# A change to a kernel

A Trainium2 kernel in raw Bass. Each change is traced through the code before it is run; then its result is given, and at the end why.

## The inputs

From the reference program:

~~~python
D_MODEL = 1024
BATCH = 1
SEQ = 512
DEPTH = 1
MEM_LEN = 256
HEAD_DIM = 64
ATTN_WIDTH = D_MODEL // 2
N_Q_HEADS = ATTN_WIDTH // HEAD_DIM
N_KV_HEADS = N_Q_HEADS // 4
Q_PER_KV = N_Q_HEADS // N_KV_HEADS
WINDOW = 128
BLOCK = 128
CONV_CH = D_MODEL // 4
CONV_WIDTH = 31
MEM_WIDTH = D_MODEL // 4
N_MEM_HEADS = MEM_WIDTH // HEAD_DIM
MIX_WIDTH = ATTN_WIDTH + CONV_CH + MEM_WIDTH
ROPE_THETA = 500000.0
ROPE_DIM = HEAD_DIM // 4
D_FF = 256 * math.ceil(8 * D_MODEL / 3 / 256)
EPS = 1e-6
Q_COLS = N_Q_HEADS * HEAD_DIM
KV_COLS = N_KV_HEADS * HEAD_DIM
GLU_COLS = 2 * CONV_CH
MQ_COLS = N_MEM_HEADS * HEAD_DIM
IN_COLS = Q_COLS + 2 * KV_COLS + GLU_COLS + MQ_COLS
SPLITS = [Q_COLS, Q_COLS + KV_COLS, Q_COLS + 2 * KV_COLS, Q_COLS + 2 * KV_COLS + GLU_COLS]
DEPTH_2 = 2
N_MIXERS = 2
N_HEADS = 16
N_KV_HEADS_2 = 4
GROUP = N_HEADS // N_KV_HEADS_2
IDX_HEADS = 8
IDX_DIM = 64
TOPK_MAX = 256
Q_BLOCK = 128
ROPE_THETA_2 = 10000.0
CONV_WIDTH_2 = 3
NORM_EPS = 1e-6
def setup_inputs(seed=0):
    out = dict(first_inputs(seed))
    for name, value in second_inputs(seed + 1).items():
        if name != "x":
            out[name + "_2"] = value
    return out
def setup_inputs(seed=0):
    import zlib
    import numpy as np
    out = dict(_drawn_inputs(seed))
    spreads = {}
    factors = {'g_q': 7.972,
     'g_k': 7.877,
     'sinks': 64.0,
     'b_dw': 3.859,
     'g_conv_ln': 2.918,
     'b_conv_ln': 8.0,
     'g_mem': 8.0,
     'g_mq': 8.0,
     'g_mk': 8.0,
     'norm1_g_2': 4.602,
     'norm2_g_2': 7.299,
     'attn_q_norm_g_2': 8.0,
     'attn_k_norm_g_2': 8.0,
     'idx_k_ln_g_2': 8.0,
     'idx_k_ln_b_2': 8.0}
    for name, (base, spread) in spreads.items():
        noise = np.random.default_rng([zlib.crc32(name.encode()), seed]).standard_normal(out[name].shape)
        drawn = base * np.exp(spread * noise) if base else spread * noise
        out[name] = __import__('jax').numpy.asarray(drawn.astype(out[name].dtype))
    for name, factor in factors.items():
        out[name] = (out[name] * factor).astype(out[name].dtype)
    return out
~~~

## The kernel

This version passes the check below. Parts that the changes do not touch are left out, as marked.

~~~python
from contextlib import ExitStack
import math
import numpy as np
import concourse.bass as bass
from concourse import mybir
ALU = mybir.AluOpType
ACT = mybir.ActivationFunctionType
F32 = mybir.dt.float32
F32R = mybir.dt.float32r
BF16 = mybir.dt.bfloat16
I32 = mybir.dt.int32
AX_X = mybir.AxisListType.X
P = 128
T = 512
D = 1024
KC = D // P
FF = 2816
FC = FF // P
M = 256
TT = T // P
MT = M // P
HD = 64
HV = HD + 1
RING = 4
LEAD = 3
WT = KC * P
DOWN_CUTS = (0, 6, 12, 17, 22)
UP_JOBS = 2 * FC
DOWN_JOBS = 4 * KC
ADA_ROWS = 2 * 6 * KC
ADA_AT = {
# ... lines 32 to 84 left out
def build(nc, A, out):
    ctx = ExitStack()
    with ctx:
# ... lines 88 to 96 left out
        w_raw = keep("w_raw", RING * WT)
        w_hi = keep("w_hi", RING * WT, F32R)
        w_lo = keep("w_lo", RING * WT, F32R)
        tmp = keep("tmp", 4 * T)
        ssum = keep("ssum", T)
        ada_raw = keep("ada_raw", 4 * T)
        gate_room = keep("gate_room", T)
# ... lines 104 to 107 left out
        hid_hi, hid_lo = stage_memory([("hid_hi", FC * T, F32R), ("hid_lo", FC * T, F32R)])
# ... lines 109 to 128 left out
        hid_below, hid_whole = stage_memory([("hid_below", FC * T, F32), ("hid_whole", FC * T, F32)])
        _, t_hi_up, t_lo_up = stage_memory([("under_t_up", (FC + 6) * T, F32), ("t_hi_up", 8 * T, F32R), ("t_lo_up", 8 * T, F32R)])
        _, t_sum_below, h_below = stage_memory([("under_below", 10 * T, F32), ("t_sum_below", 4 * T, F32), ("h_below", KC * T, F32)])
        _, t_sum, h_whole = stage_memory([("under_sums", (FC + 10) * T, F32), ("t_sum", 4 * T, F32), ("h_whole", KC * T, F32)])
# ... lines 133 to 160 left out
        def bank(n):
            return ps[:, n * T:(n + 1) * T]
        def chunk(t, k, width=T):
            return t[:, k * width:(k + 1) * width]
# ... lines 165 to 167 left out
        def f32(ap):
            return ap.bitcast(F32)
# ... lines 170 to 177 left out
        first_job, at = {}, 0
# ... lines 179 to 191 left out
        w_hi_done = sem("w_hi_done")
        w_lo_done = sem("w_lo_done")
        job_done = sem("job_done")
        silu_done = sem("silu_done")
        hid_done = sem("hid_done")
        hid_hi_done = sem("hid_hi_done")
        hid_lo_done = sem("hid_lo_done")
# ... lines 199 to 210 left out
        gate_scaled = sem("gate_scaled")
        up_scaled = sem("up_scaled")
# ... lines 213 to 215 left out
        h_lo_done = sem("h_lo_done")
# ... lines 217 to 230 left out
        t_sum_done = sem("t_sum_done")
        t_hi_done = sem("t_hi_done")
        t_lo_done = sem("t_lo_done")
        shift_gap_done = sem("shift_gap_done")
# ... lines 235 to 243 left out
        RAW = {n: first_job[stage] for n, stage in enumerate(("ffn0", "mixA", "ffn1", "mixB", "ffn2", "mixC", "ffn3"))}
        RAW_PAIRS = {n: 2 if n == 0 else 1 for n in RAW}
# ... lines 246 to 262 left out
        def shift_out(n, s):
            return shifted[:, 2 * (n - 3) + s:2 * (n - 3) + s + 1]
# ... lines 265 to 416 left out
        TAB = ["ang", "turns", "whole", "r1p", "r1", "r2p", "r2", "r3p", "r3", "clamp"]
        d_conv = Marks(sem("d_conv"), [(t, c) for c in range(2) for t in range(CONV_A)])
        d_misc = Marks(sem("d_misc"),
                       ["geff0", "g0_scaled", "a0_scaled", "onesA", "ident16A", "mask16A", "mem_rstd"] +
                       [("mem", k) for k in range(KC)] +
                       ["qinvA", "qscA", "qnsA", "ctr0", "ctr1", "conv_sqs", "conv_rstd", "conv_n0", "conv_n1", "geff1", "geff2", "shift3", "ki_scaled", "wi_scaled", "onesB", "ident16B", "mask16B", "ki_ctr", "ki_g",
                        "qinvB", "qscB", "qnsB", "shift4", "geff3", "shift5", "c_scaled", "z_scaled", "shift6"])
# ... lines 424 to 446 left out
        def after(eng, marks, key):
            eng.wait_ge(marks.sem, marks.value[key])
        def after_nth(eng, marks, n):
            if n >= 0:
# ... lines 451 to 459 stand in the diff
        def down_width(s, by_parts, ends):
            q = s + LEAD
            if ends and q >= 8:
                return WT
            part = q // 2 if by_parts and q < 8 else q % 4
            return (DOWN_CUTS[part + 1] - DOWN_CUTS[part]) * P
# ... lines 466 to 472 stand in the diff
            return at + (HW if name in ("A12", "S4", "A22") else 0)
        def raw_half(n, u, which):
# ... lines 475 to 490 left out
        def kept_part(u, name):
# ... lines 492 to 495 left out
            return tmp[:, at:at + HT]
        def sum_room(n):
            return chunk(tmp, 3)
# ... lines 499 to 512 stand in the diff
            def load(first, i, step, src):
                slot, width = first % RING, src.shape[-1]
                sp.wait_ge(w_lo_done, i * step + (first + 1))
                sp.dma_start(w_raw[:, slot * WT:slot * WT + width], src).then_inc(w_in[slot], 16)
            def tile_of(w, n):
                return A[w][bass.ds(n, 1), :, :].rearrange("a p n -> (a p) n")
            def up_tile(n, i, s):
                load(first_job[f"ffn{n}"] + s, i, 4, tile_of(f"{('gate', 'up')[s % 2]}{n}", i * 2 + s // 2))
            def ffn(n):
                J = first_job[f"ffn{n}"]
                if n:
                    for s in range(4):
                        up_tile(n, 0, s)
# ... lines 526 to 535 stand in the diff
                             .rearrange("a p n -> (a p) n"))
            def project(stage, count):
                J = first_job[stage]
                with sp.Fori(0, count // 4) as i:
                    for s in range(4):
                        load(J + s, i, 4, tile_of(WEIGHTS[stage], i * 4 + s))
            sp.dma_start(cols[:, :], A["cols"]).then_inc(consts_in, 16)
            for k in range(KC):
                if k < 2:
                    up_tile(0, 0, k)
                sp.dma_start(chunk(x, k), A["x"][k]).then_inc(x_in[k], 16)
# ... lines 547 to 593 left out
        def _(pool):
# ... lines 595 to 630 left out
            def tables(which, positions, freq, turn):
                pool.wait_ge(hid_done, (turn - 1) * FC + 12)
# ... lines 633 to 635 left out
                pool.dma_start(tab_one.bitcast(I32), A[positions]).then_inc(pos_in, 16)
                pool.wait_ge(pos_in, 16 * turn)
                def did(step):
# ... lines 639 to 646 stand in the diff
                stands("ang")
                pool.tensor_scalar(tab_two, tab_one, 1.0 / TWO_PI, ROUNDER, ALU.mult, ALU.add).then_inc(did("turns"), 1)
                stands("turns")
                pool.tensor_scalar(tab_two, tab_two, ROUNDER, None, ALU.subtract).then_inc(did("whole"), 1)
                for part, step, before in ((PI_A, "r1", "whole"), (PI_B, "r2", "r1"), (PI_C, "r3", "r2")):
                    stands(before)
                    pool.tensor_scalar(tab_sin, tab_two, part, None, ALU.mult).then_inc(did(step + "p"), 1)
                    stands(step + "p")
                    pool.tensor_tensor(tab_one, tab_one, tab_sin, ALU.subtract).then_inc(did(step), 1)
# ... lines 656 to 717 left out
        def _(pe):
# ... lines 719 to 756 left out
            def first_two(js, n, pairs=1):
                hi, lo = raw_halves(n)
                for pair in range(pairs):
                    last = pair == pairs - 1
# ... lines 761 to 777 left out
            def ffn(n):
                J = first_job[f"ffn{n}"]
                N = 2 * n
                hid_hi, hid_lo, _, t_hi, t_lo, _, _ = places(n)
                def up(i, first=False, normed_first=None):
                    if first:
                        first_two(J, N, RAW_PAIRS.get(N, 1))
                    if normed_first == 0:
                        pe.wait_ge(hid_done, i * 2 + (n * FC + 1))
                        take(J + 1, i)
                        for k in range(KC):
                            pe.wait_ge(h_lo_done, N * KC + k + 1)
                            for s in range(2):
                                mm = product(None, bank(s), [(weights(J + s, k), moving(k))], k == 0, k == KC - 1)
                                if k == KC - 1:
                                    mm.then_inc(job_done, 1)
                    for s in range(2 * RAW_PAIRS.get(N, 1) if first else 2 if normed_first == 0 else 0, 4):
                        if s % 2 == 0:
                            pe.wait_ge(hid_done, i * 2 + (n * FC + s // 2 + 1))
                        take(J + s, i)
                        ready = (lambda k: pe.wait_ge(h_lo_done, N * KC + k + 1)) if s == normed_first else None
                        product(ready, bank(s), [(weights(J + s, k), moving(k)) for k in range(KC)], True, True)\
                            .then_inc(job_done, 1)
# ... lines 801 to 811 left out
                                      t_lo[:, k * WT + f * HT:k * WT + (f + 1) * HT])
# ... lines 813 to 819 stand in the diff
                    pe.wait_ge(first_lo_done, i * 2 + (m + 1))
                    half_product(a, "A11", h_moving(0, 0), True, False).then_inc(part_done, 1)
# ... lines 822 to 834 left out
                def down(i, by_parts=False):
                    for s in range(8):
                        tile, part = (s % 2, s // 2) if by_parts else (s // 4, s % 4)
                        js = J + UP_JOBS + s
                        if by_parts and s == 0:
                            pe.wait_ge(hid_done, n * FC + FC - 2 + 3)
                        pe.wait_ge(hid_lo_done, n * FC + DOWN_CUTS[part + 1] + 2)
                        if part == 0:
                            pe.wait_ge(x_done, i * 2 + (8 * (2 * n + 1) + tile - 1))
                        take(js, i, 8)
                        c0, c1 = DOWN_CUTS[part], DOWN_CUTS[part + 1]
                        product(None, bank(4 + tile),
                                [(weights(js, c - c0), (chunk(hid_hi, c), chunk(hid_lo, c))) for c in range(c0, c1)],
                                part == 0, part == 3).then_inc(job_done, 1)
# ... lines 849 to 865 stand in the diff
                with pe.Fori(0, KC // 4) as i:
# ... lines 867 to 926 left out
            def turn_tile(tiles, m):
# ... lines 928 to 932 left out
                rows, blocks = (8 if t == "wi" else P), (MT if t[:2] == "mv" else TT)
# ... lines 934 to 1004 left out
            def pair_score(pair, q_of, k_of, ident, mask):
# ... lines 1006 to 1009 left out
                for half in range(2):
                    rows = slice(half * HD, (half + 1) * HD)
# ... lines 1012 to 1146 left out
            def index_pair(pair):
# ... lines 1148 to 1153 left out
                for half, (b, h) in enumerate(pair):
                    n = (b + 1) * P
                    rows = slice(half * HD, (half + 1) * HD)
# ... lines 1157 to 1221 left out
        def _(act):
# ... lines 1223 to 1228 left out
            def lead(first, i=0, step=4):
                if first + LEAD < JOBS or step > 4:
                    split(first + LEAD, i, step)
# ... lines 1232 to 1239 left out
            def norm(n, shift):
# ... lines 1241 to 1252 left out
                for k in range(KC):
# ... lines 1254 to 1260 left out
                    if n == 0 and k == 1:
                        act.wait_ge(gate_scaled, 1)
                        act.activation(gate_room[:, :], gate_room[:, :], ACT.Silu).then_inc(silu_done, 1)
            def tables(which, sign):
# ... lines 1265 to 1268 left out
                act.activation(tab_cos, tab_two, ACT.Sin, bias=tiny[:, 1:2], scale=-1.0)\
                    .then_inc(a_misc.at((which, "cos")), 1)
            def ffn(n, shift, next_gain=None):
# ... lines 1272 to 1309 stand in the diff
                def gate_silu(u):
                    act.wait_ge(job_done, unit_job(n, u) + 1 + RING)
# ... lines 1312 to 1322 stand in the diff
                    at = half_of(n, "A11")
                    act.activation(w_hi[:, at:at + WT], w_raw[:, (unit_job(n, u) % RING) * WT:(unit_job(n, u) % RING + 1) * WT],
# ... lines 1325 to 1331 stand in the diff
                    at = half_of(n, "S3")
                    act.activation(w_hi[:, at:at + HW], sum_room(n), ACT.Copy).then_inc(third_hi_done, 1)
                def second_high_of(u, i, which):
                    act.wait_ge(w_sum_done, i * 8 + (4 * nth_unit(n, u) + W_SUM[("S4", "S1")[which]]))
                    act.wait_ge(job_done, i * 4 + (unit_job(n, u - 1) + 1 + which + RING))
                    at, slot = half_of(n, ("S2", "S1")[which]), (unit_job(n, u) + which) % RING
                    act.activation(w_hi[:, at:at + WT], w_raw[:, slot * WT:(slot + 1) * WT], ACT.Copy).then_inc(w_hi_done, 1)
                def keep_part(i, u, name):
                    m = nth_unit(n, u)
                    act.wait_ge(part_done, i * 10 + (5 * m + PART[name]))
                    if name == "A11":
                        act.wait_ge(hid_done, i * 2 + (n * FC + u + 1))
                    if name == "S1":
                        act.wait_ge(hid_done, i * 2 + (n * FC + u + 2))
# ... lines 1346 to 1352 stand in the diff
                        for f in range(3):
                            hidden_high(f)
                        early_down(0)
                    else:
                        first_high_of(v, i, e)
# ... lines 1358 to 1372 left out
                    act.activation(gate_sum(u), gate_sum(u), ACT.Silu).then_inc(silu_done, 1)
                    if not last:
                        second_high_of(v, i, 1)
                def early_down(s):
# ... lines 1377 to 1381 left out
                    else:
                        act.wait_ge(job_done, job + 1)
# ... lines 1384 to 1410 stand in the diff
                            split(J + UP_JOBS + s + LEAD, i, 8, down_width(s, by_parts, ends))
                        if first and s == 2 and n < 2:
                            tables(("tabA", "tabB")[n], col(("sign_a", "sign_b")[n]))
                        if first and s == 3 and n == 0:
                            act.wait_ge(c_in, 16)
                            act.activation(c_over, c_over, ACT.Silu).then_inc(c_ready, 1)
                        if by_parts and s < 4:
                            if s == 0:
                                act.wait_ge(job_done, J + UP_JOBS + RING)
                            for u in range(6 + 4 * s, 10 + 4 * s):
                                hidden_high(u)
                        if by_parts and n < 3 and s >= 6:
                            square_x(2 * n + 1, s - 6, s - 6)
                            raw_high(s - 6, next_gain)
# ... lines 1425 to 1440 stand in the diff
                else:
                    down(0, False, by_parts=True)
                    with act.Fori(1, KC // 2 - 1) as i:
                        down(i, False)
                    down(KC // 2 - 1, True)
# ... lines 1446 to 1486 left out
            def query_std(which, count):
                mine = [QUERIES[which == "B"].index(t) for t in TURNED_SQUARES if t[1] == which]
                first, last = 2 * TT * mine[0], 2 * TT * (mine[-1] + 1)
# ... lines 1490 to 1502 left out
            def exp_pair(pair, p, width, qsc):
# ... lines 1504 to 1507 left out
                for half in range(2):
                    at = (2 * (X % 2) + half) * width
                    act.activation(p[:, at:at + n], scores_of(pair, n)[:, half, :], ACT.Exp,
                                   bias=small2(1, pair)[:, half:half + 1], scale=qsc[:, q + half:q + half + 1])\
# ... lines 1512 to 1697 left out
        def _(dve):
# ... lines 1699 to 1703 left out
            def lead(first, i=0, step=4):
                if first + LEAD < JOBS or step > 4:
                    split(first + LEAD, i, step)
# ... lines 1707 to 1736 left out
            def norm(n, gain, shift):
# ... lines 1738 to 1747 left out
                rstd, ring = bank(6), 3
                if n == 0:
                    ring = 2
                    dve.tensor_copy(ssum[:, :], rstd).then_inc(rstd_kept, 1)
                    dve.wait_ge(rstd_kept, 1)
                    dve.wait_ge(job_done, 2 + RING)
                    dve.tensor_tensor(gate_room[:, :], bank(0), ssum[:, :], ALU.mult).then_inc(gate_scaled, 1)
                    dve.tensor_tensor(chunk(tmp, 2), bank(1), ssum[:, :], ALU.mult).then_inc(up_scaled, 1)
                for k in range(KC + 1):
                    if k < KC:
                        if k >= ring:
                            dve.wait_ge(h_lo_done, KC * n + k - ring + 1)
                        dve.scalar_tensor_tensor(fresh(n, k, ring), chunk(x, k), gain[:, k:k + 1], rstd,
                                                 ALU.mult, ALU.mult).then_inc(normed, 1)
# ... lines 1762 to 1768 stand in the diff
                                                 f32(chunk(h_hi, k - 1)), ALU.add, ALU.subtract)\
                            .then_inc(h_lo_done, 1)
                if n:
                    dve.tensor_copy(ssum[:, :], rstd).then_inc(rstd_kept, 1)
                    dve.wait_ge(rstd_kept, n + 1)
                if n in SHIFTED:
                    after(dve, p_misc, f"shift{n}")
                    for s in range(2):
                        width = shift_sum(n, s).shape[-1]
# ... lines 1778 to 1787 stand in the diff
                                         col(g, 0, KC), ALU.add, ALU.mult).then_inc(d_misc.at(f"geff{n}"), 1)
            def ada_row(stage, r):
# ... lines 1790 to 1797 left out
                dve.tensor_tensor_reduce(ada_tile[slot], ada_tile[slot], c_row(stage), 1.0, col("ada_b", to), ALU.mult, ALU.add,
                                         modc[:, to:to + 1]).then_inc(ada_done, 1)
            def ffn(n, gain, shift, gates, next_gain=None):
# ... lines 1801 to 1854 stand in the diff
                    dve.wait_ge(t_sum_done, first + 1)
                    dve.scalar_tensor_tensor(t_room(t_sum, k, 1), far[:, high], up_shift, t_room(t_sum, k, 0),
                                             ALU.add, ALU.subtract).then_inc(t_sum_done, 1)
                    dve.wait_ge(t_sum_done, first + 3)
# ... lines 1859 to 1865 stand in the diff
                    raw_arrived(dve, n, u, i, 0)
                    raw_arrived(dve, n, u, i, 1)
                    if nth_unit(n, u):
                        dve.wait_ge(third_lo_done, i * 2 + nth_unit(n, u))
                    dve.tensor_tensor(sum_room(n), raw_half(n, u, 0), raw_half(n, u, 2), ALU.add).then_inc(w_sum_done, 1)
                def first_sum(u, i):
                    dve.wait_ge(w_sum_done, i * 8 + (4 * nth_unit(n, u) + W_SUM["S3"]))
                    dve.tensor_tensor(raw_half(n, u, 2), raw_half(n, u, 2), raw_half(n, u, 3), ALU.add).then_inc(w_sum_done, 1)
                def second_sum(u, i):
                    dve.wait_ge(first_lo_done, i * 2 + (nth_unit(n, u) + 1))
                    dve.wait_ge(w_sum_done, i * 8 + (4 * nth_unit(n, u) + W_SUM["S1"]))
                    dve.tensor_tensor(raw_half(n, u, 0), raw_half(n, u, 0), raw_half(n, u, 2), ALU.add).then_inc(w_sum_done, 1)
                def fourth_sum(u, i):
                    dve.wait_ge(w_sum_done, i * 8 + (4 * nth_unit(n, u) + W_SUM["S2"]))
                    dve.tensor_tensor(raw_half(n, u, 1), raw_half(n, u, 1), raw_half(n, u, 0), ALU.add).then_inc(w_sum_done, 1)
                def first_low_of(u, i):
                    at, slot = half_of(n, "A11"), unit_job(n, u) % RING
                    dve.wait_ge(first_hi_done, i * 2 + (nth_unit(n, u) + 1))
                    dve.tensor_tensor(w_lo[:, at:at + WT], chunk(w_raw, slot, WT), f32(w_hi[:, at:at + WT]),
                                      ALU.subtract).then_inc(first_lo_done, 1)
                def third_low_of(u, i):
                    at = half_of(n, "S3")
                    dve.wait_ge(third_hi_done, i * 2 + (nth_unit(n, u) + 1))
                    dve.tensor_tensor(w_lo[:, at:at + HW], sum_room(n), f32(w_hi[:, at:at + HW]),
                                      ALU.subtract).then_inc(third_lo_done, 1)
                def second_low_of(u, i, which):
                    at, slot = half_of(n, ("S2", "S1")[which]), (unit_job(n, u) + which) % RING
                    dve.wait_ge(w_hi_done, i * 4 + (unit_job(n, u) + which + 1))
# ... lines 1894 to 1911 stand in the diff
                def up_and_gate(u):
                    dve.wait_ge(job_done, unit_job(n, u) + 2 + RING)
                    dve.wait_ge(silu_done, n * FC + u + 1)
                    dve.tensor_tensor(chunk(hid_whole, u), chunk(tmp, u % 2), bank(2 * (u % 2) + 1), ALU.mult)                        .then_inc(hid_done, 1)
                def whole_low(u):
# ... lines 1917 to 1923 stand in the diff
                            whole_low(f)
                        split(J + UP_JOBS, width=down_width(0 - LEAD, True, False))
# ... lines 1926 to 1934 left out
                    dve.tensor_tensor(unit_bank(u, "e"), kept_part(u, "S3"), kept_part(u, "S1"), ALU.add).then_inc(up_sum_done, 1)
# ... lines 1936 to 1941 left out
                    dve.tensor_tensor(both, both, gate_banks(u), ALU.add).then_inc(gate_sum_done, 1)
# ... lines 1943 to 1947 left out
                    dve.wait_ge(silu_done, i * 2 + (n * FC + u + 1))
                    dve.wait_ge(up_sum_done, i * 2 + (m + 1))
                    dve.scalar_tensor_tensor(hid_whole[:, bass.ds(i * (2 * T) + u * T, T)].rearrange("p (h t) -> p h t", h=2),
                                             up_banks(u), -1.0, both, ALU.mult, ALU.mult).then_inc(hid_done, 1)
# ... lines 1952 to 1988 stand in the diff
                            ada_row(f"ffn{n}", sum(map(sum, ADA_AT[f"ffn{n}"][:i])) + r)
                        if last and s == 6:
# ... lines 1991 to 2010 left out
                        if s % 4 == 3 and not by_parts:
                            t = s // 4
                            update_x(2 * n + 1, i * 2 + t, 4 + t, gates, J + UP_JOBS + s, i, 8)
                            if n < 3:
                                sum_x(2 * n + 1, i * 2 + t, t)
                            if next_gain is not None:
# ... lines 2017 to 2036 stand in the diff
                        down(i, False)
                    down(KC // 2 - 1, True)
# ... lines 2039 to 2096 left out
            def pair_max(pair, qns):
                n, q = keys_of(pair), query_column(pair)
                top_, shift = small2(0, pair), small2(1, pair)
# ... lines 2100 to 2447 left out
    for n, (gate, up, down, l) in enumerate(ffns):
# ... lines 2449 to 2486 left out
~~~

## The check

Each version is built for the chip and then run in the instruction-level simulator with its race detector on. The run must end, and the outputs must be finite and agree with the reference within bounds. A version can fail by a data race, a semaphore race, a deadlock, NaN or inf, wrong values, a read of memory that it has not written, or a refusal by the build. The simulator fills memory that was never written with NaN and refuses most reads of bytes that still belong to an earlier tile. The race detector takes semaphore waits and drains, with what follows from them, as order. Queue order serves between TensorE's matmuls and transposes, except in the row-tile case below; on another engine it does not order a compute instruction's write after an earlier compute instruction's read, whatever the distance. It also counts as data races, when nothing orders them, two engines on one PSUM bank and 32-partition quadrant, reads included; two matmuls from different row tiles of one tiling mode into one bank and quadrant; and two Pool instructions in which different Q7 cores both read or both write the same 16 partitions, the cores being counted from each operand's start partition. A wait on an engine's compute instruction covers its earlier compute instructions. Most reads of SBUF or PSUM bytes last written under another tensor's name are refused, padding included.

## Change 1, to the kernel above

~~~diff
--- before.py
+++ after.py
@@ -451,9 +451,8 @@
                 eng.wait_ge(marks.sem, n + 1)
         HT = T // 2
         HW = WT // 2
-        UNIT0 = 4
-        UNITS = FC - UNIT0
-        SEVEN = (1, 2, 3)
+        UNIT0 = (6, 4, 4, 4)
+        UNITS = [FC - first for first in UNIT0]
         PART = {"A11": 1, "A12": 2, "S2": 3, "S1": 4, "S3": 5}
         KEPT = {"A11": 1, "S2": 2, "S1": 3, "S3": 4}
         W_SUM = {"S3": 1, "S1": 2, "S2": 3, "S4": 4}
@@ -466,7 +465,7 @@
         def unit_job(n, u):
             return first_job[f"ffn{n}"] + 2 * u
         def nth_unit(n, u):
-            return UNITS * SEVEN.index(n) + u - UNIT0
+            return sum(UNITS[:n]) + u - UNIT0[n]
         def half_of(n, name):
             slot = {"A11": 0, "A12": 0, "S3": 1, "S2": 2, "S4": 2, "S1": 3, "A22": 3}[name]
             at = ((first_job[f"ffn{n}"] + slot) % RING) * WT
@@ -499,14 +498,14 @@
         def t_place(t, k):
             return t[:, k * WT:(k + 1) * WT]
         def places(n):
-            if n == 2 and n in SEVEN:
+            if n == 2:
                 return hid_lo, hid_hi, hid_below, t_hi_up, t_lo_up, t_sum_below, h_below
             return hid_hi, hid_lo, hid_whole, t_hi, t_lo, t_sum, h_whole
         def t_room(t_sum, k, f=None):
             at = (k % 2) * WT
             return t_sum[:, at:at + WT] if f is None else t_sum[:, at + f * HT:at + (f + 1) * HT]
         def fresh(n, k, ring):
-            return chunk(places(n // 2)[6], k) if n % 2 == 0 and n // 2 in SEVEN else chunk(tmp, k % ring)
+            return chunk(places(n // 2)[6], k) if n % 2 == 0 else chunk(tmp, k % ring)
         block = ctx.enter_context(nc.Block())
         @block.sync
         def _(sp):
@@ -526,10 +525,9 @@
                 with sp.Fori(1, FC // 2) as i:
                     for s in range(4):
                         up_tile(n, i, s)
-                if n in SEVEN:
-                    for s in range(8):
-                        load(J + UP_JOBS + s, 0, 4, A[f"down{n}"][s % 2, :, DOWN_CUTS[s // 2] * P:DOWN_CUTS[s // 2 + 1] * P])
-                with sp.Fori(2 if n in SEVEN else 0, KC) as j:
+                for s in range(8):
+                    load(J + UP_JOBS + s, 0, 4, A[f"down{n}"][s % 2, :, DOWN_CUTS[s // 2] * P:DOWN_CUTS[s // 2 + 1] * P])
+                with sp.Fori(2, KC) as j:
                     for s in range(4):
                         load(J + UP_JOBS + s, j, 4,
                              A[f"down{n}"][bass.ds(j, 1), :, DOWN_CUTS[s] * P:DOWN_CUTS[s + 1] * P]
@@ -639,8 +637,7 @@
                     return g_misc.at((which, step))
                 def stands(step):
                     after(pool, g_misc, (which, step))
-                    if turn - 1 in SEVEN:
-                        pool.wait_ge(hid_done, (turn - 1) * FC + 10 + (["pos"] + TAB).index(step))
+                    pool.wait_ge(hid_done, (turn - 1) * FC + 10 + (["pos"] + TAB).index(step))
                 pool.tensor_copy(tab_two, tab_one.bitcast(I32)).then_inc(did("pos"), 1)
                 stands("pos")
                 pool.tensor_scalar(tab_one, tab_two, freq, None, ALU.mult).then_inc(did("ang"), 1)
@@ -813,7 +810,7 @@
                 def h_moving(row, half):
                     return lambda k: moving(row * (KC // 2) + k, half * HT, HT)
                 def unit(i, e):
-                    u = UNIT0 + e
+                    u = UNIT0[n] + e
                     m, F, g = nth_unit(n, u), n * FC + u, unit_job(n, u)
                     a, b, c = (unit_bank(u, what) for what in "abc")
                     pe.wait_ge(hid_done, i * 2 + (F + 1))
@@ -849,17 +846,14 @@
                 up(0, True, 2)
                 if n == 0:
                     up(1, False, 0)
-                if n in SEVEN:
-                    up(1)
-                    pe.wait_ge(t_lo_done, KC // 2 * (SEVEN.index(n) + 1))
-                    with pe.Fori(0, UNITS // 2) as i:
-                        for e in range(2):
-                            unit(i, e)
-                    down(0, True)
-                else:
-                    with pe.Fori(2 if n == 0 else 1, FC // 2) as i:
-                        up(i)
-                with pe.Fori(1 if n in SEVEN else 0, KC // 2) as i:
+                for i in range(2 if n == 0 else 1, UNIT0[n] // 2):
+                    up(i)
+                pe.wait_ge(t_lo_done, KC // 2 * (n + 1))
+                with pe.Fori(0, UNITS[n] // 2) as i:
+                    for e in range(2):
+                        unit(i, e)
+                down(0, True)
+                with pe.Fori(1, KC // 2) as i:
                     down(i)
             def project(stage, r, ready_sem, ready, hi, lo):
                 J = first_job[stage]
@@ -1272,38 +1266,14 @@
                 norm(2 * n, shift)
                 J = first_job[f"ffn{n}"]
                 hid_hi, _, hid_whole, t_hi, _, t_sum, _ = places(n)
-                def up(i, first=False):
-                    for s in range(4):
-                        if first and n == 0:
-                            if s == 0:
-                                lead(J + 3, i)
-                        elif not (first and s == 0):
-                            lead(J + s, i)
-                        u = s // 2
-                        F = n * FC + u
-                        if first and s == 0 and n == 0:
-                            pass
-                        elif first and s % 2 == 0 and u < RAW_PAIRS.get(2 * n, 0):
-                            act.wait_ge(gate_scaled, n + 2 if n else u + 1)
-                            if n < 2:
-                                act.activation(chunk(tmp, u), chunk(tmp, u), ACT.Silu).then_inc(silu_done, 1)
-                            else:
-                                act.activation(chunk(tmp, u), chunk(tmp, u), ACT.Silu, bias=shift_out(2 * n, 0))\
-                                    .then_inc(silu_done, 1)
-                        elif s % 2 == 0:
-                            act.wait_ge(job_done, i * 4 + (J + s + 1 + RING))
-                            act.wait_ge(hid_done, i * 2 + (F + 1))
-                            act.activation(chunk(tmp, u), bank(s), ACT.Silu).then_inc(silu_done, 1)
-                        else:
-                            act.wait_ge(hid_done, i * 2 + (F + 3))
-                            act.activation(hid_hi[:, bass.ds(i * (2 * T) + u * T, T)], chunk(tmp, 2 + u), ACT.Copy)\
-                                .then_inc(hid_hi_done, 1)
                 def hidden_high(u):
                     act.wait_ge(hid_done, n * FC + u + 3)
                     act.activation(chunk(hid_hi, u), chunk(hid_whole, u), ACT.Copy).then_inc(hid_hi_done, 1)
                 def raw_silu():
                     act.wait_ge(gate_scaled, n + 2)
-                    if n < 2:
+                    if n == 0:
+                        act.activation(chunk(tmp, 1), chunk(tmp, 1), ACT.Silu).then_inc(silu_done, 1)
+                    elif n == 1:
                         act.activation(chunk(tmp, 0), chunk(tmp, 0), ACT.Silu).then_inc(silu_done, 1)
                     else:
                         act.activation(chunk(tmp, 0), chunk(tmp, 0), ACT.Silu, bias=shift_out(2 * n, 0)).then_inc(silu_done, 1)
@@ -1312,11 +1282,11 @@
                     act.wait_ge(hid_done, n * FC + u + 1)
                     act.activation(chunk(tmp, u % 2), bank(2 * (u % 2)), ACT.Silu).then_inc(silu_done, 1)
                 def t_high(k):
-                    act.wait_ge(t_sum_done, 4 * (KC // 2 * SEVEN.index(n) + k + 1))
+                    act.wait_ge(t_sum_done, 4 * (KC // 2 * n + k + 1))
                     act.activation(t_place(t_hi, k), t_room(t_sum, k), ACT.Copy, scale=-1.0).then_inc(t_hi_done, 1)
                 def first_high_of(u, i, e):
                     raw_arrived(act, n, u, i, 0)
-                    if u == UNIT0 and e is None:
+                    if u == UNIT0[n] and e is None:
                         act.wait_ge(job_done, unit_job(n, u) + 1)
                     else:
                         act.wait_ge(part_done, i * 10 + (5 * nth_unit(n, u - 1) + PART["A12"]))
@@ -1325,7 +1295,7 @@
                                    ACT.Copy).then_inc(first_hi_done, 1)
                 def third_high_of(u, i, e):
                     act.wait_ge(w_sum_done, i * 8 + (4 * nth_unit(n, u) + W_SUM["S3"]))
-                    if u == UNIT0 and e is None:
+                    if u == UNIT0[n] and e is None:
                         act.wait_ge(job_done, unit_job(n, u) + 2)
                     else:
                         act.wait_ge(part_done, i * 10 + (5 * nth_unit(n, u - 1) + PART["S3"]))
@@ -1346,7 +1316,7 @@
                     act.activation(kept_part(u, name), unit_bank(u, "c" if name == "S1" else "a"), ACT.Copy)\
                         .then_inc(part_kept, 1)
                 def unit(i, e, last=False):
-                    u = UNIT0 + e
+                    u = UNIT0[n] + e
                     v = u + 1
                     keep_part(i, u, "A11")
                     if last:
@@ -1384,27 +1354,42 @@
                     cut = slice(slot * WT, slot * WT + down_width(s - LEAD, True, False))
                     act.activation(w_hi[:, cut], w_raw[:, cut], ACT.Copy).then_inc(w_hi_done, 1)
                 def units():
-                    raw_silu()
-                    lead(J + 1)
-                    t_high(0)
-                    lead(J + 2)
-                    gate_silu(1)
-                    lead(J + 3)
-                    t_high(1)
-                    lead(J + 4)
-                    gate_silu(2)
-                    first_high_of(UNIT0, 0, None)
-                    t_high(2)
-                    t_high(3)
-                    third_high_of(UNIT0, 0, None)
-                    second_high_of(UNIT0, 0, 0)
-                    gate_silu(3)
-                    second_high_of(UNIT0, 0, 1)
-                    with act.Fori(0, UNITS // 2 - 1) as i:
+                    U = UNIT0[n]
+                    if n == 0:
+                        lead(J + 3)
+                        raw_silu()
+                        lead(J + 4)
+                        t_high(0)
+                        t_high(1)
+                        lead(J + 5)
+                        gate_silu(2)
+                        t_high(2)
+                        lead(J + 6)
+                        t_high(3)
+                        lead(J + 7)
+                        gate_silu(3)
+                    else:
+                        raw_silu()
+                        lead(J + 1)
+                        t_high(0)
+                        lead(J + 2)
+                        gate_silu(1)
+                        lead(J + 3)
+                        t_high(1)
+                    lead(J + 2 * U - 4)
+                    gate_silu(U - 2)
+                    first_high_of(U, 0, None)
+                    for k in range(2 if n else 4, 4):
+                        t_high(k)
+                    third_high_of(U, 0, None)
+                    second_high_of(U, 0, 0)
+                    gate_silu(U - 1)
+                    second_high_of(U, 0, 1)
+                    with act.Fori(0, UNITS[n] // 2 - 1) as i:
                         for e in range(2):
                             unit(i, e)
-                    unit(UNITS // 2 - 1, 0)
-                    unit(UNITS // 2 - 1, 1, last=True)
+                    unit(UNITS[n] // 2 - 1, 0)
+                    unit(UNITS[n] // 2 - 1, 1, last=True)
                 def down(i, last, by_parts=False, first=False, ends=False):
                     for s in range(8):
                         if not (last and s >= 8 - LEAD):
@@ -1425,16 +1410,11 @@
                         if s % 4 == 3 and n < 3 and not by_parts:
                             square_x(2 * n + 1, i * 2 + s // 4, s // 4)
                             raw_high(i * 2 + s // 4, next_gain)
-                if n in SEVEN:
-                    units()
-                else:
-                    up(0, True)
-                    with act.Fori(1, FC // 2) as i:
-                        up(i)
+                units()
                 if n in (1, 2):
                     after(act, d_misc, f"geff{2 * n - 2}")
                 if n < 3:
-                    down(0, False, by_parts=n in SEVEN, first=True)
+                    down(0, False, by_parts=True, first=True)
                     with act.Fori(1, KC // 2 - 1) as i:
                         down(i, False)
                     down(KC // 2 - 1, False, ends=True)
@@ -1762,7 +1742,7 @@
                     if n == 0 and k == 3:
                         dve.wait_ge(up_scaled, 1)
                         dve.wait_ge(silu_done, 1)
-                        dve.tensor_tensor(chunk(tmp, 2), gate_room[:, :], chunk(tmp, 2), ALU.mult).then_inc(hid_done, 1)
+                        dve.tensor_tensor(chunk(hid_whole, 0), gate_room[:, :], chunk(tmp, 2), ALU.mult).then_inc(hid_done, 1)
                     if k:
                         dve.wait_ge(h_hi_done, KC * n + k)
                         dve.scalar_tensor_tensor(chunk(h_lo, k - 1), fresh(n, k - 1, ring), shift[:, k - 1:k],
@@ -1778,10 +1758,10 @@
                         copied = dve.tensor_copy(shift_out(n, s)[0:width, :],
                                                  bank(7)[0:width, 8 + 2 * (n - 3) + s:9 + 2 * (n - 3) + s])
                     copied.then_inc(d_misc.at(f"shift{n}"), 1)
-                if n % 2 == 0 and n // 2 in SEVEN:
+                if n % 2 == 0:
                     dve.tensor_tensor(shift_gap[:, :], shift[:, 0:KC // 2], shift[:, KC // 2:KC], ALU.subtract)\
                         .then_inc(shift_gap_done, 1)
-                    dve.wait_ge(shift_gap_done, SEVEN.index(n // 2) + 1)
+                    dve.wait_ge(shift_gap_done, n // 2 + 1)
             def gains(n, g, scale_at):
                 dve.wait_ge(ada_done, (ADA_GROUPS.index(scale_at) + 1) * KC)
                 dve.scalar_tensor_tensor(geff[:, n * KC:(n + 1) * KC], modc[:, scale_at * KC:(scale_at + 1) * KC], 1.0,
@@ -1801,54 +1781,12 @@
                 norm(2 * n, gain, shift)
                 J = first_job[f"ffn{n}"]
                 hid_hi, hid_lo, hid_whole, t_hi, t_lo, t_sum, h_whole = places(n)
-                def hidden_low(i, u):
-                    dve.wait_ge(hid_hi_done, i * 2 + (n * FC + u + 1))
-                    at = bass.ds(i * (2 * T) + u * T, T)
-                    dve.tensor_tensor(hid_lo[:, at], chunk(tmp, 2 + u), f32(hid_hi[:, at]), ALU.subtract)\
-                        .then_inc(hid_lo_done, 1)
-                def up(i, first=False):
-                    for s in range(4):
-                        if first and n == 0:
-                            if s == 0:
-                                lead(J + 3, i)
-                        elif not (first and s == 0):
-                            lead(J + s, i)
-                        u = s // 2
-                        raw = first and u < RAW_PAIRS.get(2 * n, 0)
-                        if first and n == 0 and s < 2:
-                            if s == 1:
-                                hidden_low(i, u)
-                        elif raw and s % 2 == 0:
-                            dve.wait_ge(h_lo_done, KC * (2 * n + 1))
-                            dve.wait_ge(job_done, J + s + 1 + RING)
-                            dve.tensor_tensor(chunk(tmp, u), bank(s), ssum[:, :], ALU.mult).then_inc(gate_scaled, 1)
-                        elif raw:
-                            dve.wait_ge(job_done, J + s + 1 + RING)
-                            dve.wait_ge(hid_lo_done, n * FC + u + 1)
-                            dve.tensor_tensor(chunk(tmp, 2 + u), bank(s), ssum[:, :], ALU.mult).then_inc(up_scaled, 1)
-                            dve.wait_ge(up_scaled, n + 2 if n else u + 1)
-                            dve.wait_ge(silu_done, n * FC + u + 1)
-                            if n < 2:
-                                dve.tensor_tensor(chunk(tmp, 2 + u), chunk(tmp, u), chunk(tmp, 2 + u), ALU.mult)\
-                                    .then_inc(hid_done, 1)
-                            else:
-                                after(dve, d_misc, f"shift{2 * n}")
-                                dve.scalar_tensor_tensor(chunk(tmp, 2 + u), chunk(tmp, 2 + u), shift_out(2 * n, 1),
-                                                         chunk(tmp, u), ALU.add, ALU.mult).then_inc(hid_done, 1)
-                            hidden_low(i, u)
-                        elif s % 2:
-                            dve.wait_ge(job_done, i * 4 + (J + s + 1 + RING))
-                            dve.wait_ge(silu_done, i * 2 + (n * FC + u + 1))
-                            dve.wait_ge(hid_lo_done, i * 2 + (n * FC + u + 1))
-                            dve.tensor_tensor(chunk(tmp, 2 + u), chunk(tmp, u), bank(s), ALU.mult)\
-                                .then_inc(hid_done, 1)
-                            hidden_low(i, u)
                 def t_sums(k):
-                    first, near, far = 4 * (KC // 2 * SEVEN.index(n) + k), chunk(h_whole, k), chunk(h_whole, k + KC // 2)
+                    first, near, far = 4 * (KC // 2 * n + k), chunk(h_whole, k), chunk(h_whole, k + KC // 2)
                     low, up_shift = slice(0, HT), shift[:, k + KC // 2:k + KC // 2 + 1]
                     high = slice(HT, T)
                     if k >= 2:
-                        dve.wait_ge(t_lo_done, KC // 2 * SEVEN.index(n) + k - 1)
+                        dve.wait_ge(t_lo_done, KC // 2 * n + k - 1)
                     dve.tensor_tensor(t_room(t_sum, k, 0), near[:, high], near[:, low], ALU.subtract).then_inc(t_sum_done, 1)
                     dve.scalar_tensor_tensor(t_room(t_sum, k, 2), near[:, high], shift_gap[:, k:k + 1], far[:, high],
                                              ALU.add, ALU.subtract).then_inc(t_sum_done, 1)
@@ -1859,7 +1797,7 @@
                     dve.scalar_tensor_tensor(t_room(t_sum, k, 3), far[:, low], up_shift, t_room(t_sum, k, 1),
                                              ALU.add, ALU.subtract).then_inc(t_sum_done, 1)
                 def t_low(k):
-                    dve.wait_ge(t_hi_done, KC // 2 * SEVEN.index(n) + k + 1)
+                    dve.wait_ge(t_hi_done, KC // 2 * n + k + 1)
                     dve.scalar_tensor_tensor(t_place(t_lo, k), t_room(t_sum, k), -1.0, f32(t_place(t_hi, k)),
                                              ALU.mult, ALU.subtract).then_inc(t_lo_done, 1)
                 def third_sum(u, i):
@@ -1894,18 +1832,24 @@
                     dve.tensor_tensor(w_lo[:, at:at + WT], chunk(w_raw, slot, WT), f32(w_hi[:, at:at + WT]),
                                       ALU.subtract).then_inc(w_lo_done, 1)
                 def raw_gate():
+                    u = 1 if n == 0 else 0
                     dve.wait_ge(h_lo_done, KC * (2 * n + 1))
-                    dve.wait_ge(job_done, J + 1 + RING)
-                    dve.tensor_tensor(chunk(tmp, 0), bank(0), ssum[:, :], ALU.mult).then_inc(gate_scaled, 1)
+                    dve.wait_ge(job_done, J + 2 * u + 1 + RING)
+                    dve.tensor_tensor(chunk(tmp, u), bank(2 * u), ssum[:, :], ALU.mult).then_inc(gate_scaled, 1)
                 def raw_up():
-                    dve.wait_ge(job_done, J + 2 + RING)
-                    dve.tensor_tensor(chunk(tmp, 2), bank(1), ssum[:, :], ALU.mult).then_inc(up_scaled, 1)
+                    u = 1 if n == 0 else 0
+                    dve.wait_ge(job_done, J + 2 * u + 2 + RING)
+                    dve.tensor_tensor(chunk(tmp, 2 + u), bank(2 * u + 1), ssum[:, :], ALU.mult).then_inc(up_scaled, 1)
                 def raw_both():
                     dve.wait_ge(up_scaled, n + 2)
-                    dve.wait_ge(silu_done, n * FC + 1)
-                    if n < 2:
+                    if n == 0:
+                        dve.wait_ge(silu_done, 2)
+                        dve.tensor_tensor(chunk(hid_whole, 1), chunk(tmp, 1), chunk(tmp, 3), ALU.mult).then_inc(hid_done, 1)
+                    elif n == 1:
+                        dve.wait_ge(silu_done, n * FC + 1)
                         dve.tensor_tensor(chunk(hid_whole, 0), chunk(tmp, 0), chunk(tmp, 2), ALU.mult).then_inc(hid_done, 1)
                     else:
+                        dve.wait_ge(silu_done, n * FC + 1)
                         after(dve, d_misc, f"shift{2 * n}")
                         dve.scalar_tensor_tensor(chunk(hid_whole, 0), chunk(tmp, 2), shift_out(2 * n, 1), chunk(tmp, 0),
                                                  ALU.add, ALU.mult).then_inc(hid_done, 1)
@@ -1917,7 +1861,7 @@
                     dve.wait_ge(hid_hi_done, n * FC + u + 1)
                     dve.tensor_tensor(chunk(hid_lo, u), chunk(hid_whole, u), f32(chunk(hid_hi, u)), ALU.subtract)                        .then_inc(hid_lo_done, 1)
                 def unit(i, e, last=False):
-                    u = UNIT0 + e
+                    u = UNIT0[n] + e
                     v, m = u + 1, nth_unit(n, u)
                     if last:
                         for f in range(3):
@@ -1952,37 +1896,60 @@
                     if not last:
                         second_low_of(v, i, 1)
                 def units():
-                    raw_gate()
-                    raw_up()
-                    t_sums(0)
-                    raw_both()
-                    lead(J + 1)
-                    t_sums(1)
-                    t_low(0)
-                    lead(J + 2)
-                    up_and_gate(1)
-                    lead(J + 3)
-                    t_sums(2)
-                    t_low(1)
-                    lead(J + 4)
-                    t_sums(3)
-                    t_low(2)
-                    third_sum(UNIT0, 0)
-                    first_sum(UNIT0, 0)
-                    first_low_of(UNIT0, 0)
-                    t_low(3)
-                    second_sum(UNIT0, 0)
-                    fourth_sum(UNIT0, 0)
-                    up_and_gate(2)
-                    third_low_of(UNIT0, 0)
-                    second_low_of(UNIT0, 0, 0)
-                    up_and_gate(3)
-                    second_low_of(UNIT0, 0, 1)
-                    with dve.Fori(0, UNITS // 2 - 1) as i:
+                    U = UNIT0[n]
+                    if n == 0:
+                        lead(J + 3)
+                        raw_gate()
+                        raw_up()
+                        t_sums(0)
+                        raw_both()
+                        lead(J + 4)
+                        t_sums(1)
+                        t_low(0)
+                        t_sums(2)
+                        t_low(1)
+                        lead(J + 5)
+                        up_and_gate(2)
+                        t_sums(3)
+                        t_low(2)
+                        lead(J + 6)
+                        t_low(3)
+                        lead(J + 7)
+                        up_and_gate(3)
+                        lead(J + 8)
+                    else:
+                        raw_gate()
+                        raw_up()
+                        t_sums(0)
+                        raw_both()
+                        lead(J + 1)
+                        t_sums(1)
+                        t_low(0)
+                        lead(J + 2)
+                        up_and_gate(1)
+                        lead(J + 3)
+                        t_sums(2)
+                        t_low(1)
+                        lead(J + 4)
+                        t_sums(3)
+                        t_low(2)
+                    third_sum(U, 0)
+                    first_sum(U, 0)
+                    first_low_of(U, 0)
+                    if n:
+                        t_low(3)
+                    second_sum(U, 0)
+                    fourth_sum(U, 0)
+                    up_and_gate(U - 2)
+                    third_low_of(U, 0)
+                    second_low_of(U, 0, 0)
+                    up_and_gate(U - 1)
+                    second_low_of(U, 0, 1)
+                    with dve.Fori(0, UNITS[n] // 2 - 1) as i:
                         for e in range(2):
                             unit(i, e)
-                    unit(UNITS // 2 - 1, 0)
-                    unit(UNITS // 2 - 1, 1, last=True)
+                    unit(UNITS[n] // 2 - 1, 0)
+                    unit(UNITS[n] // 2 - 1, 1, last=True)
                 def down(i, last, by_parts=False, rows=(0,) * 8):
                     for s in range(8):
                         for r in range(sum(rows[:s]), sum(rows[:s + 1])):
@@ -2017,20 +1984,13 @@
                                 raw_low(2 * n + 1, i * 2 + t, next_gain)
                         if last and n in LEADS and s == 7:
                             split(J + UP_JOBS + s + LEAD, i, 8)
-                if n in SEVEN:
-                    units()
-                else:
-                    up(0, True)
-                    if n == 0:
-                        up(1)
-                    with dve.Fori(2 if n == 0 else 1, FC // 2) as i:
-                        up(i)
+                units()
                 if n in (1, 2):
                     after(dve, d_misc, f"geff{2 * n - 2}")
                 if n < 3:
                     clear_sum(2 * n + 1)
                     for i in range(KC // 2):
-                        down(i, i == KC // 2 - 1, by_parts=i == 0 and n in SEVEN, rows=ADA_AT[f"ffn{n}"][i])
+                        down(i, i == KC // 2 - 1, by_parts=i == 0, rows=ADA_AT[f"ffn{n}"][i])
                 else:
                     down(0, False, by_parts=True)
                     with dve.Fori(1, KC // 2 - 1) as i:
~~~

### Trace

1. Hunks in order.
- Constants: `SEVEN` goes; `UNIT0 = (6, 4, 4, 4)`, so `UNITS` = [16, 18, 18, 18].
- `nth_unit`: per-ffn offset for the unit semaphores.
- `places`, `fresh`: ffn0's normed chunks move from `tmp` to `h_whole`.
- Sync: ffn0's first eight down loads go by parts.
- Pool `tables`: `stands` also waits on `hid_done` for turn 1.
- PE: ffn0 runs `up` for i = 0, 1, 2, then 16 units, then `down(0, True)`.
- Act and DVE: `up` removed; `units()` gains an n == 0 head; `raw_*` use pair 1 for ffn0; `norm(0)` writes `hid_whole` chunk 0 instead of `tmp` chunk 2.

2. Counters. `nth_unit` gives 0..15 for n = 0, 16..33 for n = 1, 34..51 and 52..69. These are contiguous, so `first_hi_done` (one per unit), `part_done` (five) and `w_sum_done` (four) stay aligned. `t_sum_done`, `t_hi_done`, `t_lo_done` and `shift_gap_done` now start at n = 0, and their formulas use n and n + 1. PE's `t_lo_done >= 4*(n+1)` is 4 for ffn0, matching four `t_low` calls.

3. Slots. `first_job["ffn0"]` is 0. Unit 6 starts at job 12, slot 0, and unit 7 at job 14, slot 2. With UNIT0 = 4 it was job 8, also slot 0. `half_of` puts A11 in slot 0. UNIT0 is even in both cases, so parity-based banks keep their phase.

4. Does every plain job of ffn0 get split? `lead(first)` splits `first + 3`. Act calls J+3 to J+7 and then `lead(J + 2 * U - 4)` = J+8, giving jobs 6..11. DVE calls J+3..J+8, the same. The old code also began at `lead(J + 3)`, so jobs 0..5 are split elsewhere. Job 12 belongs to the first unit, so nothing is skipped or doubled. For n >= 1 the calls are J+1..J+4, giving up to job 7 with unit job 8, unchanged.

5. PE in ffn0. `up(0, True, 2)` does the raw pairs 0 and 1. `up(1, False, 0)` does jobs 4 and 5 after `hid_done >= 3`, then pair 3 after `hid_done >= 4`. `range(2, 3)` gives `up(2)`: pair 4 waits for 5, pair 5 for 6. With base 2, each wait means that the pair two before has left its banks. `hid_done` rises once in `norm` (3), once in `raw_both` (4), then in `up_and_gate(2..5)` to 8. Unit 6 waits for `F + 1` = 7, that is pair 4.

6. Raw pair 1. `raw_gate` waits `J + 3 + RING` and reads bank 2 into `tmp` 1; `raw_up` waits `J + 4 + RING` and reads bank 3 into `tmp` 3. `gate_scaled` reaches 2, which `raw_silu` wants as n + 2; `silu_done` reaches 2, which `raw_both` wants; `up_scaled` reaches 2. Pair 0's silu comes from `gate_room` in norm. `gate_silu(2)` then wants `hid_done >= 3` and makes `silu_done` 3, which `up_and_gate(2)` awaits.

7. Could the two new heads wait on each other? Act: split 6, raw_silu, split 7, t_high 0 and 1, split 8, silu 2, t_high 2, split 9, t_high 3, split 10, silu 3, split 11. DVE: split 6, raw, t_sums 0, product, split 7, t_sums 1, t_low 0, t_sums 2, t_low 1, split 8, product 2, t_sums 3, t_low 2, split 9, t_low 3, split 10, product 3, split 11. `t_sums(2)` needs `t_lo_done >= 1`, already issued; `t_sums(3)` needs 2, also issued. Split 8 needs job 4, which needs only pair 0's product. Split 10 needs job 6, released by `raw_both`; split 11 needs job 7. Each item's counterpart precedes it on the other queue, so no cycle arises.

8. First unit. `first_high_of(6, 0, None)` waits `job_done >= 13`, job 8 done with base 4, freeing slot 0; `third_high_of` waits 14, job 9; `second_high_of` waits 15 and 16, jobs 10 and 11. Act has issued `gate_silu(4)` before these, and DVE's product 4 follows `fourth_sum`, which needs act only up to `first_high_of`. PE can run job 10 because its wait, 6, is pair 3's product. Act's `gate_silu(5)` wants 6 too. The Fori runs 7 trips of two, plus two more: 16 units.

9. Does `third_sum` overwrite `tmp` 3 while `raw_both` still reads it? Queue order on DVE does not order that. `raw_arrived` waits for job 12's load, and the load waited `w_lo_done >= 13`, DVE's split of job 8, issued after `raw_both`. A wait on that later DVE instruction covers it.

10. `tmp` 2 still holds pair 0's up value until norm's k == 3 product; that product now lands in `hid_whole` 0, and `whole_low(0)` and `hidden_high(0)` read it there. `gate_silu(3)` overwrites `tmp` 1 after `hid_done >= 4`, so after `raw_both`.

11. Arena. `hid_whole` is 22T..44T; `t_sum` 32T..36T lies on its chunks 10..13 and `h_whole` 36T..44T on 14..21. Plain pairs plus units reach chunk 10 only at u = 10; PE enters the units after all `t_low`, and unit products depend on PE. Those bytes are free by then. `t_sums(0)` reads `h_whole` after `raw_gate`'s `h_lo_done >= KC`, which covers every norm write, and `shift_gap_done >= 1` covers the gap.

12. Is ffn0's raw copy of x beneath `h_whole`? Norm now writes there after `job_done >= 2 + RING` only, with raw jobs 2 and 3 possibly reading. `raw_halves` and its memory are left out, so no overlap can be shown.

13. Down. Loads number 8 + 6*4 = 32. Tile `s % 2` and part `s // 2` match PE's `by_parts` choice, and `down_width` agrees. PE runs i = 0 and then 1..3; act and DVE take `by_parts` at i = 0. Hidden chunks 6 and up overwrite the t operands after `job_done >= J + UP_JOBS + RING`.

14. A new dependence: act's s == 3 split needs down job 2, which needs low parts through chunk 11, made by DVE at s = 0 and 1. Act's `c_ready` comes after that split. If DVE took an ada row at s <= 1 of i = 0 and waited for `c_ready`, a cycle would close. `ADA_AT` and the wait inside `ada_row` are left out, so this stays unproved.

15. Pool: turn 1 wants `hid_done` of at most 10 + 10 = 20, below ffn0's final 24, and as far as the printed lines show only act's table work at down s == 2 follows it. No cycle.

16. No printed line fails. The riskiest new access is `tmp` 3 reused by `third_sum`, closed by the load's `w_lo_done` wait. The doubts left are the raw copy's place and the ada rows of i = 0, both in omitted lines. The forecast is a pass.

Verdict before the run: it passes the check (chance of passing: 72 in 100).

### Result

The version passed the check. It also gave the right result on a Trainium2 chip.

## Why change 1 passed

A near version failed with a data race:

~~~text
RaceCondition: Single-core race (core 0)
READ(w_raw) without proper synchronization with prior op WRITE(w_raw) that updates w_in3 to 64, but this READ only waited on w_in3 >= 48. The prior op is SDMA packets on HWDGE queue of SP (qSPDynamicHW) engines 0,1,2,3,4,5,6,7,8,9,10,11,12,13,14,15 (#25 on engine 0).
Prior Instruction I-104 :  SP DMACopy wait:S[w_lo_done]>=R[SP_tmp_101] out=[dt.float32@w_raw_set+3072:[[4096, 128], [1, 1024]], R64[SP_bcreg0_lo:SP_bcreg0_hi]] in=[dt.float32@in_up0_set:R[SP_tmp_98][[1024, 128], [1, 1024]], R64[SP_bcreg0_lo:SP_bcreg0_hi]] queue=qSPDynamicHW mode=Copy oob_is_err=True cce_op=AluOpType.bypass single_packet=False ant_dge_precooked=True  update:S[w_in3]+=16
[cut]
~~~

From that version to this one (the hunks that bear on the fault; 2 others are left out):

~~~diff
--- before.py
+++ after.py
@@ -1361,12 +1361,12 @@
                         lead(J + 4)
                         t_high(0)
+                        t_high(1)
                         lead(J + 5)
-                        t_high(1)
-                        for u in range(2, U - 2):
-                            gate_silu(u)
-                            lead(J + 2 * u + 2)
-                            if u < 4:
-                                t_high(u)
-                            lead(J + 2 * u + 3)
+                        gate_silu(2)
+                        t_high(2)
+                        lead(J + 6)
+                        t_high(3)
+                        lead(J + 7)
+                        gate_silu(3)
                     else:
                         raw_silu()
@@ -1907,19 +1907,15 @@
                         t_sums(1)
                         t_low(0)
+                        t_sums(2)
+                        t_low(1)
                         lead(J + 5)
-                        for u in range(2, U - 2):
-                            t_sums(u)
-                            t_low(u - 1)
-                            up_and_gate(u)
-                            lead(J + 2 * u + 2)
-                            lead(J + 2 * u + 3)
-                        lead(J + 2 * U - 4)
-                        if U > 4:
-                            t_low(3)
-                        else:
-                            t_sums(2)
-                            t_low(1)
-                            t_sums(3)
-                            t_low(2)
+                        up_and_gate(2)
+                        t_sums(3)
+                        t_low(2)
+                        lead(J + 6)
+                        t_low(3)
+                        lead(J + 7)
+                        up_and_gate(3)
+                        lead(J + 8)
                     else:
                         raw_gate()
~~~

Most fragile is how often each `w_raw` slot is split. `load` refills a slot on a count alone: `sp.wait_ge(w_lo_done, i * step + (first + 1))`. Here Act and DVE each call `lead` once for J+3..J+8, so jobs 6..11 are split once, and job 12 belongs to the first unit, whose own waits start there.

The near version breaks this. With U = 6 its loop makes `lead(J+6)` to `lead(J+9)`, and `lead(J + 2 * U - 4)` then repeats J+8 on both engines. Job 12 is split early and job 11 a second time. Job 11 lies in slot 3, where loads 3, 7, 11 and 15 raise `w_in3` to 16, 32, 48 and 64. The message shows the load that reaches 64, at offset 3072 (slot 3) from `in_up0`: job 15. Its wait is `w_lo_done >= 16`, which the first split of job 11 meets (12 splits, base 4). The second split's read waits only for 48, so nothing keeps load 15 off it.

The message does not name the reader; the repeated J+8 split, by Act or DVE, is likely. The deciding rule is in the code: the refill counts rises of `w_lo_done`, so one counted split per load. The passing run on the chip agrees.

The trace in hindsight. The forecast was right. Step 4 decided it: jobs 6..11 split once on each engine, "nothing is skipped or doubled", exactly what the near version broke. Step 16, however, ranked `tmp` 3 as riskiest instead.

Step 7: job 4 "needs only pair 0's product" is false; `up(1, False, 0)` also waits through `take` and for `h_lo_done` up to 8. No cycle follows, as `norm` precedes `units()`.

Steps 12 (raw copy), 13 (place of ffn0's t operands), 14 (`ADA_AT`, `ada_row`) and 15 (the `clamp` wait, "only act's table work") rest on left-out lines; step 9 also uses the unseen `raw_arrived`. The pass settles the doubts of 12 and 14 as harmless for this build.

To carry over. When a prologue feeding a counted ring is rewritten for a different length, list the splits on each engine and check that every load is split exactly once before the next stage takes over, since a repeated split lets the refill start under a late read.
